# A change to a kernel

A Trainium2 kernel in Tile. Each change is traced through the code before it is run; then its result is given, and at the end why.

## The inputs

From the reference program:

~~~python
D_MODEL = 2048
BATCH = 1
SEQ = 256
DEPTH = 1
DEC_BATCH = 1
DEC_SEQ = 32
PAST_LEN = 128
CHUNK = 64
Q_BLOCK = 128
N_MEM = 256
EPS = 1e-6
NEG_INF = -1e30
GLA_HEADS = 4
GLA_DK = 128
GLA_DV = 256
GLA_GATE_RANK = 16
GLA_GATE_NORM = 16.0
DIFF_HEADS = 4
DIFF_DH = 64
DIFF_DV = 128
MEM_HEADS = 4
MEM_DH = 128
REL_BUCKETS = 32
REL_MAX_DIST = 128
D_FF = 5504
GLA_QK = GLA_HEADS * GLA_DK
GLA_V = GLA_HEADS * GLA_DV
DIFF_QK = DIFF_HEADS * 2 * DIFF_DH
DIFF_V = DIFF_HEADS * DIFF_DV
MEM_W = MEM_HEADS * MEM_DH
MIX_WIDTH = GLA_V + DIFF_V + MEM_W
SPLITS = (GLA_QK, GLA_QK, GLA_V, GLA_V, GLA_GATE_RANK, DIFF_QK, DIFF_QK, DIFF_V, MEM_W)
IN_WIDTH = GLA_QK * 2 + GLA_V * 2 + GLA_GATE_RANK + DIFF_QK * 2 + DIFF_V + MEM_W
kernel_name = 'hybrid_gla_diffattn_memory_macaron_step'
_first_inputs = setup_inputs
_narrow_inputs = setup_inputs
~~~

The reference program's inputs, by name, type and shape:

~~~text
x_prompt: float32 [1, 256, 2048]
x_sample: float32 [1, 32, 2048]
mem_prompt: float32 [1, 256, 2048]
cache_diff_k: float32 [1, 1, 128, 4, 128]
cache_diff_v: float32 [1, 1, 128, 4, 128]
state_gla: float32 [1, 1, 4, 128, 256]
cache_mem_k: float32 [1, 1, 256, 4, 128]
cache_mem_v: float32 [1, 1, 256, 4, 128]
rel_bias_table: float32 [32, 4]
norm_ffn1: float32 [1, 2048]
w_ffn1_in: float32 [1, 2048, 11008]
w_ffn1_out: float32 [1, 5504, 2048]
norm_mix: float32 [1, 2048]
w_in: float32 [1, 2048, 5136]
w_gla_g2: float32 [1, 16, 512]
b_gla_g: float32 [1, 512]
gla_out_norm: float32 [1, 256]
diff_q_norm: float32 [1, 64]
diff_k_norm: float32 [1, 64]
diff_lambda: float32 [1, 4, 64]
diff_out_norm: float32 [1, 128]
mem_norm: float32 [1, 2048]
w_mem_kv: float32 [1, 2048, 1024]
mem_q_norm: float32 [1, 128]
mem_k_norm: float32 [1, 128]
w_o: float32 [1, 2048, 2048]
norm_ffn2: float32 [1, 2048]
w_ffn2_in: float32 [1, 2048, 11008]
w_ffn2_out: float32 [1, 5504, 2048]
norm_final: float32 [1, 2048]
~~~

## The kernel

This version passes the check below.

~~~python
import math
from collections import deque
from contextlib import ExitStack
import concourse.bass as bass
import concourse.tile as tile
from concourse import mybir
from concourse.masks import make_identity
from concourse._compat import with_exitstack
F32 = mybir.dt.float32
F32R = mybir.dt.float32r
I32 = mybir.dt.int32
AF = mybir.ActivationFunctionType
ALU = mybir.AluOpType
AX = mybir.AxisListType
PSUM = bass.MemoryType.PSUM
DRAM = bass.MemoryType.DRAM
P = 128
NT = 288
D = 2048
KB = 16
NF = 43
EPS = 1e-6
NEG = -1e30
LAM0 = 0.8 - 0.6 * math.exp(-0.0)
TT = ((0, 128), (128, 128), (256, 32))
ACT_SET = "natural_log_exp_and_others"
C_GQ, C_GK, C_GV, C_GR, C_GLR, C_DQ, C_DK, C_DV, C_MQ = 0, 512, 1024, 2048, 3072, 3088, 3600, 4112, 4624
G_MEM, G_F1, G_MQ, G_MIX, G_F2, G_FIN, G_BG, G_GO, G_DO, G_DQ, G_N = 0, 16, 32, 33, 49, 65, 81, 85, 87, 88, 89
AHEAD = 3
@with_exitstack
def hybrid_step_kernel(
    ctx, tc,
    x_prompt, x_sample, mem_prompt, cache_diff_k, cache_diff_v, state_gla, cache_mem_k, cache_mem_v,
    rel_bias_table, norm_ffn1, w_ffn1_in, w_ffn1_out, norm_mix, w_in, w_gla_g2, b_gla_g, gla_out_norm,
    diff_q_norm, diff_k_norm, diff_lambda, diff_out_norm, mem_norm, w_mem_kv, mem_q_norm, mem_k_norm,
    w_o, norm_ffn2, w_ffn2_in, w_ffn2_out, norm_final, c_mats, c_onehot,
    y_prompt, y_sample, diff_k_prompt, diff_v_prompt, gla_state_prompt, mem_k_prompt, mem_v_prompt,
    diff_k_sample, diff_v_sample, gla_state_sample,
):
    nc = tc.nc
    pe, dve, act, sp = nc.tensor, nc.vector, nc.scalar, nc.sync
    def pool(name, bufs=1, **kw):
        return ctx.enter_context(tc.tile_pool(name=name, bufs=bufs, **kw))
    const = pool("const")
    wsp = pool("wsp", 3)
    wrp = pool("wrp", 4)
    c4p = pool("c4p", 6)
    sqp = pool("sqp", 2)
    smp = pool("smp", 14)
    psm = pool("psm", 2, space=PSUM)
    ps1 = pool("ps1", 2, space=PSUM)
    ps2 = pool("ps2", 1, space=PSUM)
    dram = pool("dram", 1, space=DRAM)
    def c4(name):
        return c4p.tile([P, 1024], F32, tag="c4", name=name)
    def s1(name):
        return ps1.tile([P, 512], F32, tag="s1", name=name)
    def s2(name):
        return ps2.tile([P, 2, 512], F32, tag="s2", name=name)
    def sm(name):
        return smp.tile([P, 32], F32, tag="sm", name=name)
    def sq2(name):
        return sqp.tile([P, 2, NT], F32, tag="sq", name=name)
    def mm(out, lhsT, rhs, start=True, stop=True):
        pe.matmul(out, lhsT, rhs, start=start, stop=stop)
    def tr(out, in_):
        k = in_.shape[0]
        pe.transpose(out, in_, ident[:k, :k])
    def tt(out, a, b, op):
        dve.tensor_tensor(out, a, b, op=op)
    def mul(out, a, b):
        dve.tensor_tensor(out, a, b, op=ALU.mult)
    def ts(out, a, s):
        dve.tensor_scalar(out, a, s, None, op0=ALU.mult)
    def stt(out, a, s, b, op0, op1):
        dve.scalar_tensor_tensor(out, a, s, b, op0=op0, op1=op1)
    def split(hi, lo, src):
        act.copy(hi, src)
        tt(lo, src, hi.bitcast(F32), ALU.subtract)
    def gscale(out, src, g):
        act.activation(out, src, AF.Copy, scale=g)
    def gsplit(hi, lo, src, g):
        gscale(hi, src, g)
        stt(lo, src, g, hi.bitcast(F32), ALU.mult, ALU.subtract)
    def exp_tables():
        act.preload_act_table_set(ACT_SET)
    chunks = []
    def add_group(w, r0, nks, cols, nc_):
        for nk in nks:
            chunks.append((w, r0, nk, cols, nc_))
            r0 += nk * P
    HALVES = ((0, 22), (22, 43))
    def kparts(n):
        return [4] * (n // 4) + ([n % 4] if n % 4 else [])
    def add_ffn(wi, wo):
        F = NF * P
        for a, b in HALVES:
            f = a
            while f < b:
                if f + 1 < b:
                    add_group(wi, 0, [4] * 4, [f * P], 256)
                    add_group(wi, 0, [4] * 4, [F + f * P], 256)
                    f += 2
                else:
                    add_group(wi, 0, [4] * 4, [f * P, F + f * P], 128)
                    f += 1
            for g in range(8):
                add_group(wo, a * P, kparts(b - a), [g * 256], 256)
    MIX = [(k, c, g) for k, c, n in (("dq", C_DQ, 2), ("dk", C_DK, 2), ("mq", C_MQ, 2), ("dv", C_DV, 2),
                                     ("gr", C_GR, 4), ("glr", C_GLR, 1), ("gk", C_GK, 2), ("gq", C_GQ, 2),
                                     ("gv", C_GV, 4)) for g in range(n)]
    for g in range(2):
        add_group(w_mem_kv[0], 0, [2] * 8, [g * 512], 512)
    add_ffn(w_ffn1_in[0], w_ffn1_out[0])
    for kind, c0, g in MIX:
        if kind == "glr":
            add_group(w_in[0], 0, [16], [c0], 16)
        else:
            add_group(w_in[0], 0, [4] * 4, [c0 + g * 256], 256)
    for r0 in (1024, 0):
        for g in range(8):
            add_group(w_o[0], r0, [4] * 2, [g * 256], 256)
    add_ffn(w_ffn2_in[0], w_ffn2_out[0])
    staged, halved = {}, {}
    nxt = [0, 0, 0]
    def load_chunk(i):
        w, r0, nk, cols, nc_ = chunks[i]
        t = wsp.tile([P, 1024], F32, tag="ws", name=f"ws{i}")
        n = nc_ * len(cols)
        v = t[:, :nk * n].rearrange("p (k c) -> p k c", c=n)
        for j, c0 in enumerate(cols):
            sp.dma_start(v[:, :, j * nc_:(j + 1) * nc_],
                         w[r0:r0 + nk * P, c0:c0 + nc_].rearrange("(k p) c -> p k c", p=P))
        staged[i] = t
    def split_chunk(i):
        w, r0, nk, cols, nc_ = chunks[i]
        n = nc_ * len(cols)
        t = staged.pop(i)
        wh = wrp.tile([P, 1024], F32R, tag="wh", name=f"wh{i}")
        wl = wrp.tile([P, 1024], F32R, tag="wl", name=f"wl{i}")
        split(wh[:, :n * nk], wl[:, :n * nk], t[:, :n * nk])
        halved[i] = tuple(a[:, :nk * n].rearrange("p (k c) -> p k c", c=n) for a in (wh, wl))
    def loads_to(i):
        while nxt[0] <= min(i, len(chunks) - 1):
            load_chunk(nxt[0])
            nxt[0] += 1
    def splits_to(i):
        while nxt[1] <= min(i, len(chunks) - 1):
            split_chunk(nxt[1])
            nxt[1] += 1
    def consume():
        i = nxt[2]
        nxt[2] += 1
        a = AHEAD if i >= 6 else 2
        splits_to(i + a)
        loads_to(i + a + 3)
        return chunks[i][2], halved.pop(i)
    class Thread:
        def __init__(self, lag):
            self.q, self.lag, self.ready = deque(), lag, 0
        def add(self, fn, mark=None, lag=None, delay=1, after=None):
            if not self.q:
                self.ready = max(self.ready, nxt[2] + delay)
            self.q.append((fn, mark, self.lag if lag is None else lag, after))
        def can(self):
            return self.q and self.ready <= nxt[2] and (self.q[0][3] is None or self.q[0][3] in done)
        def step(self):
            fn, mark, lag, after = self.q.popleft()
            if after:
                need(after)
            fn()
            self.ready = nxt[2] + lag
            if mark:
                done.add(mark)
        def pipe(self, steps, n, mark=None, lags=None):
            rounds = n + max(age for st in steps for _, age in st)
            for r in range(rounds):
                for k, st in enumerate(steps):
                    todo = [(fn, r - age) for fn, age in st if 0 <= r - age < n]
                    if todo:
                        self.add(lambda todo=todo: [fn(i) for fn, i in todo], lag=lags[k] if lags else None)
            if mark:
                self.add(lambda: None, mark)
    done = set()
    t_main, t_mem, t_diff, t_gla = threads = [Thread(1), Thread(2), Thread(2), Thread(2)]
    def side(most=2):
        for t in threads:
            if most and t.can():
                t.step()
                most -= 1
    def need(mark):
        while mark not in done:
            t = next(t for t in threads if any(x[1] == mark for x in t.q))
            t.step()
    def gemm(nchunk, xs, nblk=2):
        ps = psm.tile([P, 2, 512], F32, tag="m", name=f"m{nxt[2]}")
        k = 0
        for ci in range(nchunk):
            nk, (wh, wl) = consume()
            for part in range(2):
                for b in range(nblk):
                    cs = slice(b * P, (b + 1) * P)
                    o = ps[:, b, :NT]
                    for j in range(nk):
                        xh, xl = xs(k + j)
                        if part == 0:
                            mm(o, wh[:, j, cs], xh, ci == 0 and j == 0, False)
                            mm(o, wh[:, j, cs], xl, False, False)
                        else:
                            mm(o, wl[:, j, cs], xh, False, ci == nchunk - 1 and j == nk - 1)
            k += nk
            if ci < nchunk - 1:
                side()
        return ps
    fstack = [None]
    def open_ffn():
        st = ExitStack()
        fstack[0] = (st, st.enter_context(tc.tile_pool(name=f"h{nxt[2]}", bufs=1)),
                     st.enter_context(tc.tile_pool(name=f"ft{nxt[2]}", bufs=1)))
    def close_ffn():
        fstack[0][0].close()
    open_ffn()
    ft = fstack[0][2]
    gmem = ft.tile([16, P], F32, name="gmem")
    sp.dma_start(gmem, mem_norm.rearrange("o (r c) -> (o r) c", c=P))
    mems = {}
    def load_mem(j, parts=1):
        t = mems[j] = c4(f"mem{j}").rearrange("p (m c) -> p m c", c=512)
        src = mem_prompt[0, :, j * 512:(j + 1) * 512].rearrange("(m p) c -> p m c", p=P)
        n = 512 // parts
        for k in range(parts):
            cs = slice(k * n, (k + 1) * n)
            sp.dma_start(t[:, :, cs], src[:, :, cs])
            if parts > 1:
                loads_to(k)
    load_mem(0, 2)
    load_mem(1)
    loads_to(2)
    xtiles = {}
    def load_x(half, t):
        t0, n = TT[t]
        a = c4(f"x{half}{t}")
        src = x_prompt[0, t0:t0 + n] if t < 2 else x_sample[0]
        sp.dma_start(a[:n, :], src[:, half * 1024:(half + 1) * 1024])
        xtiles[half, t] = a
    garow = ft.tile([17, P], F32, name="garow")
    exp_tables()
    ident = const.tile([P, P], F32, name="ident")
    make_identity(nc, ident)
    ones = const.tile([P, P], F32, name="ones")
    dve.memset(ones, 1.0)
    x_res = const.tile([P, KB, NT], F32, name="x_res")
    uh = const.tile([P, KB, NT], F32R, name="uh")
    ul = const.tile([P, KB, NT], F32R, name="ul")
    acc = const.tile([P, NT], F32, name="acc")
    G = const.tile([P, G_N], F32, name="G")
    dkc = const.tile([P, 4, P], F32, name="dkc")
    dvc = const.tile([P, 512], F32, name="dvc")
    Bx = const.tile([P, 4, 384], F32, name="Bx")
    Bs = const.tile([P, 160], F32, name="Bs")
    lam = const.tile([P, 1], F32, name="lam")
    mkn = ft.tile([P, P], F32, name="mkn")
    gdk = const.tile([P, 64], F32, name="gdk")
    mats = const.tile([P, 544], F32, name="mats")
    bones, tri, smask = mats[:, 0:128], mats[:, 128:256], mats[:, 256:544]
    bcols = bones.rearrange("p (b c) -> p b c", c=64)[:, :, 0]
    def gcol(i):
        return G[:, i:i + 1]
    def rsq(out, src, n, rows=P, scale=1.0, tiles=None):
        w = src.shape[1]
        v, r, t = tiles or (sm(f"rs{k}")[:rows, :w] for k in range(3))
        dve.tensor_scalar(v, src, 1.0 / n, EPS, op0=ALU.mult, op1=ALU.add)
        act.activation(r, v, AF.Ln)
        act.activation(r, r, AF.Exp, scale=-0.5)
        mul(t, v, r)
        stt(t, t, -0.5 * scale, r, ALU.mult, ALU.mult)
        stt(out, t, 1.5 * scale, r, ALU.add, ALU.mult)
    def rsq_all(out, sums, v, n):
        ps = s1("sums")
        mm(ps[:, :NT], ones, sums)
        rsq(out, ps[:, :NT], n, tiles=(v, out, sums))
    T3 = (0, 128, 160)
    def tok_sums(ps, block):
        for t, t0 in enumerate(T3):
            mm(ps[:, t:t + 1], block[:, t0:t0 + P], ones[:, 0:1])
    fresh = [True]
    def prep_sq(i):
        sq = sq2("sq")
        act.activation(sq, x_res[:, 2 * i:2 * i + 2, :], AF.Square)
        if fresh[0]:
            tt(acc, sq[:, 0, :], sq[:, 1, :], ALU.add)
            fresh[0] = False
        else:
            for j in range(2):
                tt(acc, acc, sq[:, j, :], ALU.add)
    def prep_u(i, g0):
        for b in (2 * i, 2 * i + 1):
            gsplit(uh[:, b, :], ul[:, b, :], x_res[:, b, :], gcol(g0 + b))
    Rt = {}
    def later_R(name):
        def f():
            R = const.tile([P, NT], F32, tag="R", name=f"R_{name}")
            rsq_all(R, acc, sq2("rw")[:, 0, :], float(D))
            fresh[0] = True
            Rt[0] = R
        t_main.add(f, f"R_{name}")
    def Rb(n):
        return Rt[0].unsqueeze(1).to_broadcast([P, n, NT])
    hp = fstack[0][1]
    mTh = hp.tile([P, 22, NT], F32R, tag="hh", name="mTh").rearrange("p a t -> p (a t)")[:, :4096]
    mTl = hp.tile([P, 22, NT], F32R, tag="hl", name="mTl").rearrange("p a t -> p (a t)")[:, :4096]
    mTh = mTh.rearrange("p (k m) -> p k m", m=256)
    mTl = mTl.rearrange("p (k m) -> p k m", m=256)
    mss = sm("mss")
    mrs = sm("mrs")
    pt = s1("gT")
    tr(pt[:, :16], gmem)
    act.copy(G[:, :16], pt[:, :16])
    def mem_piece(i):
        j, q = divmod(i, 2)
        for k in range(2):
            kb = 2 * i + k
            ps = s1(f"mt{kb}")[:, :256]
            for m in range(2):
                tr(ps[:, m * P:(m + 1) * P], mems[j][:, m, (2 * q + k) * P:(2 * q + k + 1) * P])
            gsplit(mTh[:, kb, :], mTl[:, kb, :], ps, gcol(G_MEM + kb))
    def mem_squares(j):
        for m in range(2):
            act.activation(mems[j][:, m, :], mems[j][:, m, :], AF.Square, accum_out=mss[:, 4 * m + j:4 * m + j + 1])
    def gains_a():
        pt = s1("gT")
        tr(pt[:, :17], garow)
        act.copy(G[:, 16:33], pt[:, :17])
    def x_step(i):
        half, o = divmod(i, 4)
        ps = s2(f"xt{i}")
        for b in range(2):
            for t, (t0, n) in enumerate(TT):
                c = (2 * o + b) * P
                tr(ps[:, b, t0:t0 + n], xtiles[half, t][:n, c:c + P])
        act.copy(x_res[:, 2 * i:2 * i + 2, :], ps[:, :, :NT])
        prep_u(i, G_F1)
        prep_sq(i)
    mkT_p, mv_p = {}, {}
    def mem_group(g):
        ps = psm.tile([P, 2, 512], F32, tag="m", name=f"mm{g}")
        if g == 0:
            mem_piece(0)
            splits_to(0)
            loads_to(3)
            load_mem(2)
            mem_piece(1)
            splits_to(1)
            loads_to(4)
        for ci in range(8):
            nk, (wh, wl) = consume()
            for part in range(2):
                for m in range(2):
                    ms = slice(m * P, (m + 1) * P)
                    for j in range(nk):
                        k = 2 * ci + j
                        if part == 0:
                            mm(ps[:, m, :], mTh[:, k, ms], wh[:, j, :], k == 0, False)
                            mm(ps[:, m, :], mTl[:, k, ms], wh[:, j, :], False, False)
                        else:
                            mm(ps[:, m, :], mTh[:, k, ms], wl[:, j, :], False, k == 15)
            if g == 0:
                if ci < 6:
                    mem_piece(ci + 2)
                if ci % 2 == 0:
                    mem_squares(ci // 2)
                if ci == 0:
                    load_mem(3)
                for c, h, t in ((1, 0, 0), (2, 0, 1), (2, 0, 2), (3, 1, 0), (5, 1, 1), (6, 1, 2)):
                    if c == ci:
                        load_x(h, t)
                if ci == 3:
                    sp.dma_start(garow[0:16, :], norm_ffn1.rearrange("o (r c) -> (o r) c", c=P))
                    sp.dma_start(garow[16:17, :], mem_q_norm)
                if ci == 6:
                    t_main.add(gains_a)
                    for i in range(8):
                        t_main.add(lambda i=i: x_step(i), f"x{i}")
            if ci < 7:
                side()
        return ps
    def view(name):
        return c4(name).rearrange("p (m c) -> p m c", c=512)
    psk = mem_group(0)
    km = ft.tile([P, 2, 512], F32, tag="km", name="km")
    ks = sm("ks")
    km8 = km.rearrange("p m (h d) -> p (m h) d", d=P)
    def km_r():
        sp.dma_start(mkn, mem_k_norm.partition_broadcast(P))
        dve.reduce_sum(mrs[:, 0:2], mss[:, 0:8].rearrange("p (m j) -> p m j", j=4), axis=AX.X)
        rsq(mrs[:, 2:4], mrs[:, 0:2], float(D))
    def km_0():
        for m in range(2):
            ts(km[:, m, :], psk[:, m, :], mrs[:, 2 + m:3 + m])
    def km_a():
        s = ft.tile([P, 2, 512], F32, tag="kq", name="kq")
        act.activation(s, km, AF.Square)
        dve.reduce_sum(ks[:, 0:8], s.rearrange("p m (h d) -> p (m h) d", d=P), axis=AX.X)
        rsq(ks[:, 8:16], ks[:, 0:8], 128.0)
    def km_b():
        for j in range(8):
            stt(km8[:, j, :], km8[:, j, :], ks[:, 8 + j:9 + j], mkn, ALU.mult, ALU.mult)
        sp.dma_start(mem_k_prompt[0, 0].rearrange("(m p) h d -> p m (h d)", p=P), km)
    def km_c():
        mkT_p[0] = c4("mkT_p").rearrange("p (h m) -> p h m", m=256)
        for g in range(2):
            pv = s1(f"mkt{g}").rearrange("p (h m) -> p h m", m=256)
            for h in range(2):
                for m in range(2):
                    tr(pv[:, h, m * P:(m + 1) * P], km8[:, 4 * m + 2 * g + h, :])
            gscale(mkT_p[0][:, 2 * g:2 * g + 2, :], pv, gcol(G_MQ))
    side()
    t_mem.add(km_r, lag=3)
    t_mem.add(km_0)
    psv = mem_group(1)
    mv_p = view("mv_p")
    def mv_0():
        for m in range(2):
            ts(mv_p[:, m, :], psv[:, m, :], mrs[:, 2 + m:3 + m])
    def mv_1():
        sp.dma_start(mem_v_prompt[0, 0].rearrange("(m p) h d -> p m (h d)", p=P), mv_p)
    need("x7")
    mv_0()
    for f in (mv_1, km_a, km_b, km_c):
        t_mem.add(f, delay=6)
    later_R("ffn1")
    side()
    S = {}
    def lam_a():
        ld = S["ld"] = sq2("ld").rearrange("p a c -> p (a c)")[:, :256]
        sp.dma_start(ld, diff_lambda[0].rearrange("a d -> (a d)").unsqueeze(0).partition_broadcast(P))
        sp.dma_start(gdk, diff_k_norm.partition_broadcast(P))
        sp.dma_start(mats, c_mats[:, 128:672])
    def lam_b():
        l4 = S.pop("ld").rearrange("p (a b d) -> p a b d", a=2, b=2)
        pr = sq2("pr").rearrange("p a c -> p (a c)")[:, :128].rearrange("p (a d) -> p a d", d=64)
        mul(pr, l4[:, :, 0, :], l4[:, :, 1, :])
        lt = S["lt"] = sm("lt")
        dve.reduce_sum(lt[:, 0:2], pr, axis=AX.X)
        act.activation(lt[:, 2:4], lt[:, 0:2], AF.Exp)
        stt(lam, lt[:, 2:3], LAM0, lt[:, 3:4], ALU.add, ALU.subtract)
    def gains_b():
        a = S["grow"] = c4("grow")[:, :P]
        for r, n, src in ((G_MIX, 16, norm_mix), (G_F2, 16, norm_ffn2), (G_FIN, 16, norm_final), (G_BG, 4, b_gla_g),
                          (G_GO, 2, gla_out_norm), (G_DO, 1, diff_out_norm)):
            sp.dma_start(a[r - 33:r - 33 + n, :], src.rearrange("o (r c) -> (o r) c", c=P))
        for c in range(2):
            sp.dma_start(a[G_DQ - 33:G_DQ - 32, c * 64:(c + 1) * 64], diff_q_norm)
    def gains_c():
        pt = s1("gT")
        n = G_N - 33
        tr(pt[:, :n], S.pop("grow")[:n, :])
        act.copy(G[:, 33:], pt[:, :n])
        ts(gcol(G_DO), gcol(G_DO), 1.0 - LAM0)
    def mks_a():
        S["mks"] = view("mks")
        sp.dma_start(S["mks"], cache_mem_k[0, 0].rearrange("(m p) h d -> p m (h d)", p=P))
        S["mv_s"] = view("mv_s")
        sp.dma_start(S["mv_s"], cache_mem_v[0, 0].rearrange("(m p) h d -> p m (h d)", p=P))
    def mks_b(g):
        if g == 0:
            S["mkT_s"] = c4("mkT_s").rearrange("p (h m) -> p h m", m=256)
        pv = s1(f"mks{g}").rearrange("p (h m) -> p h m", m=256)
        for h in range(2):
            for m in range(2):
                tr(pv[:, h, m * P:(m + 1) * P], S["mks"][:, m, (2 * g + h) * P:(2 * g + h + 1) * P])
        gscale(S["mkT_s"][:, 2 * g:2 * g + 2, :], pv, gcol(G_MQ))
    def dks_a():
        S["dks"] = c4("dks")
        sp.dma_start(S["dks"][:, :512], cache_diff_k[0, 0].rearrange("p h d -> p (h d)"))
        sp.dma_start(dvc, cache_diff_v[0, 0].rearrange("p h d -> p (h d)"))
    def dks_b():
        pt_ = s1("dkst")
        for h in range(4):
            tr(pt_[:, h * P:(h + 1) * P], S["dks"][:, h * P:(h + 1) * P])
        gscale(dkc.rearrange("p h k -> p (h k)"), pt_, gcol(G_DQ))
    bias_d = dram.tile([4, 384], F32, name="bias_d")
    def bias_a():
        a = S["oh"] = c4("oh")
        sp.dma_start(a[:32, :384], c_onehot)
        sp.dma_start(a[:32, 384:388], rel_bias_table)
        sp.dma_start(a[:, 800:928], c_mats[:, 0:128])
    def bias_b():
        a = S["oh"]
        ps = s1("brow")
        mm(ps[:4, :384], a[:32, 384:388], a[:32, :384])
        act.copy(a[:4, 400:784], ps[:4, :384])
    def bias_c():
        sp.dma_start(bias_d, S["oh"][:4, 400:784])
    def bias_d_():
        a = S["hank"] = c4("hank").rearrange("p (h c) -> p h c", c=256)
        sp.dma_start(a, bass.AP(bias_d.tensor, bias_d.offset, [[1, P], [384, 4], [1, 256]]))
    def bias_e(g):
        pv = s1(f"bt{g}").rearrange("p (h c) -> p h c", c=256)
        for h in range(2):
            mm(pv[:, h, :], S["oh"][:, 800:928], S["hank"][:, 2 * g + h, :])
        act.copy(Bx[:, 2 * g:2 * g + 2, 128:384], pv)
    def bias_f():
        for h in range(4):
            sp.dma_start(Bs[32 * h:32 * h + 32, :], Bx[0:32, h, 128:288])
    def bias_g():
        dve.memset(Bx[0:64, :, 320:384], NEG)
        dve.tensor_copy(Bx[:, :, 0:128], Bx[:, :, 256:384])
    def wg2_a():
        S["wg2"] = c4("wg2")[:16, :512]
        sp.dma_start(S["wg2"], w_gla_g2[0])
    def s0_a():
        a = S["s0"] = c4("s0_s").rearrange("p (h e) -> p h e", e=256)
        sp.dma_start(a, state_gla[0, 0].rearrange("h d e -> d h e"))
    for f in (lam_a, lam_b, gains_b, gains_c, mks_a, lambda: mks_b(0), lambda: mks_b(1), dks_a, dks_b, bias_a, bias_b, bias_c, bias_d_,
              lambda: bias_e(0), lambda: bias_e(1), bias_f, bias_g):
        t_mem.add(f, lag=4)
    t_mem.add(wg2_a)
    t_mem.add(s0_a, "prep")
    def ffn(tag, mark, g_next, final=False):
        hp, fp = fstack[0][1], fstack[0][2]
        def ft(nm, bufs):
            return fp.tile([P, 2, NT], F32, tag=nm, bufs=bufs, name=f"{nm}_{tag}")
        def u(k):
            return uh[:, k, :], ul[:, k, :]
        for half, (a, b) in enumerate(HALVES):
            hh = hp.tile([P, 22, NT], F32R, tag="hh", name=f"hh{tag}{half}")
            hl = hp.tile([P, 22, NT], F32R, tag="hl", name=f"hl{tag}{half}")
            f = a
            while f < b:
                pair = f + 1 < b
                n = 2 if pair else 1
                ps = gemm(4, u)
                need(mark)
                gs = ft("gs", 1)[:, :n]
                sg = ft("sg", 2)[:, :n]
                mul(gs, ps[:, :n, :NT], Rb(n))
                act.activation(gs, gs, AF.Silu)
                mul(sg, gs, Rb(n))
                if pair:
                    side()
                    ps = gemm(4, u)
                    up = ps[:, :2, :NT]
                else:
                    up = ps[:, 1:2, :NT]
                hm = ft("hm", 1)[:, :n]
                mul(hm, up, sg)
                split(hh[:, f - a:f - a + n, :], hl[:, f - a:f - a + n, :], hm)
                f += n
                if f == NF:
                    exp_tables()
                side()
            for g in range(8):
                ps = gemm(len(kparts(b - a)), lambda k: (hh[:, k, :], hl[:, k, :]))
                xs = x_res[:, 2 * g:2 * g + 2, :]
                if final and half == 1 and g == 7:
                    sq = sq2("sql")
                    last_sq.append(sq)
                    for j in range(2):
                        stt(xs[:, j, :], ps[:, j, :NT], 0.5, xs[:, j, :], ALU.mult, ALU.add)
                        act.activation(sq[:, j, :], xs[:, j, :], AF.Square)
                else:
                    stt(xs, ps[:, :, :NT], 0.5, xs, ALU.mult, ALU.add)
                if half == 1:
                    if final:
                        final_pair(g)
                    else:
                        prep_sq(g)
                        prep_u(g, g_next)
                side()
    ffn("a", "R_ffn1", G_MIX)
    need("prep")
    close_ffn()
    mstack = ExitStack()
    t4p = mstack.enter_context(tc.tile_pool(name="t4p", bufs=8))
    mxp = mstack.enter_context(tc.tile_pool(name="mxp", bufs=1))
    tlp = mstack.enter_context(tc.tile_pool(name="tlp", bufs=2))
    ttp = mstack.enter_context(tc.tile_pool(name="ttp", bufs=3))
    def t4(name, dt=F32):
        return t4p.tile([P, 4, NT], dt, tag="t4", name=name)
    def tL(name):
        return tlp.tile([P, 768], F32, tag="tL", name=name)
    def tT(name):
        return ttp.tile([P, 512], F32, tag="tT", name=name)
    cdh = mxp.tile([P, 8, NT], F32R, name="cdh")
    cdl = mxp.tile([P, 8, NT], F32R, name="cdl")
    aTs = [mxp.tile([P, NT], F32, name=f"aT{i}") for i in range(2)]
    for a in aTs:
        dve.memset(a, 0.0)
    dec = mxp.tile([P, 4, 5], F32, name="dec")
    junk = mxp.tile([P, P], F32, name="junk")
    glr = mxp.tile([16, NT], F32, name="glr")
    rsm = mxp.tile([P, 9], F32, name="rsm")
    rsd = mxp.tile([P, 18], F32, name="rsd")
    osum = mxp.tile([P, 18], F32, name="osum")
    M = {}
    MS = 128 ** -0.5
    def head_sums(thread, key, rhs, n, w, out, scale):
        st = {}
        def a(g):
            if g == 0:
                st["sq"] = {}
            sq = st["sq"][g] = sq2("hsq")
            act.activation(sq, M[key][:, 2 * g:2 * g + 2, :], AF.Square)
        def b():
            ps = s1(f"hs_{key}")
            for g in range(2):
                for j in range(2):
                    h = 2 * g + j
                    for t in range(2):
                        c = (t * 4 + h) * w
                        mm(ps[:, c:c + w], st["sq"][g][:, j, t * P:(t + 1) * P], rhs)
                    mm(ps[32 * h:32 * h + 32, 8 * w:9 * w], st["sq"][g][:, j, 256:288], rhs)
            rsq(out, ps[:, 0:9 * w], n, scale=scale)
        thread.add(lambda: (a(0), a(1)))
        thread.add(b)
    def mem_a(i):
        st = M["mem", i] = {}
        q = M["mq"]
        ps = s2("msc")
        if i < 4:
            for b in range(2):
                mm(ps[:, b, :256], q[:, i, b * P:(b + 1) * P], mkT_p[0][:, i, :])
            st["s"], st["rs"] = ps[:, :, :256], rsm[:, 0:8].rearrange("p (t h) -> p t h", h=4)[:, :, i]
        else:
            for h in range(4):
                mm(ps[32 * h:32 * h + 32, 0, :256], q[:, h, 256:288], S["mkT_s"][:, h, :])
            st["s"], st["rs"] = ps[:, 0:1, :256], rsm[:, 8:9]
    def mem_e(i):
        st = M["mem", i]
        sv, rs = st["s"], st["rs"]
        n = sv.shape[1]
        p = st["p"] = tT("mp")[:, :256 * n].rearrange("p (a m) -> p a m", m=256)
        m = st["m"] = sm("mx")
        dve.reduce_max(m[:, 0:n], sv, axis=AX.X)
        stt(m[:, 2:2 + n], m[:, 0:n], -1.0, rs, ALU.mult, ALU.mult)
        for q in range(n):
            act.activation(p[:, q, :], sv[:, q, :], AF.Exp, bias=m[:, 2 + q:3 + q], scale=rs[:, q:q + 1],
                           accum_out=m[:, 4 + q:5 + q])
    def mem_n(i):
        st = M["mem", i]
        m, p = st["m"], st["p"]
        n = p.shape[1]
        dve.reciprocal(m[:, 6:6 + n], m[:, 4:4 + n])
        for q in range(n):
            ts(p[:, q, :], p[:, q, :], m[:, 6 + q:7 + q])
    def mem_b(i):
        st = M["mem", i]
        n = 2 if i < 4 else 1
        pt_ = s1("mpT")[:, :256 * n]
        pv = pt_.rearrange("p (b q) -> p b q", b=2)
        for mb in range(2):
            for b in range(n):
                tr(pv[:, mb, b * P:(b + 1) * P], st["p"][:, b, mb * P:(mb + 1) * P])
        pT = tT("mpTs")[:, :256 * n]
        act.copy(pT, pt_)
        st["pT"] = pT.rearrange("p (b q) -> p b q", b=2)
    def mem_c(i):
        pT = M.pop(("mem", i))["pT"]
        ps = s1("mo")
        if i < 4:
            for mb in range(2):
                mm(ps[:, :256], mv_p[:, mb, i * P:(i + 1) * P], pT[:, mb, :], mb == 0, mb == 1)
            split(cdh[:, 4 + i, 0:256], cdl[:, 4 + i, 0:256], ps[:, :256])
        else:
            for h in range(4):
                for mb in range(2):
                    mm(ps[:, 32 * h:32 * h + 32], S["mv_s"][:, mb, h * P:(h + 1) * P],
                       pT[:, mb, 32 * h:32 * h + 32], mb == 0, mb == 1)
            split(cdh[:, 4:8, 256:288], cdl[:, 4:8, 256:288], ps[:, :128].rearrange("p (h q) -> p h q", q=32))
    DS = 64 ** -0.5
    def dk_a(t):
        t0, n = TT[t]
        st = M["dkt", t] = {}
        ps = st["ps"] = s1("dkt")
        for h in range(4):
            tr(ps[:n, h * P:(h + 1) * P], M["dk"][:, h, t0:t0 + n])
        sq = tT("dkq")
        act.activation(sq[:n, :], ps[:n, :], AF.Square)
        s = sm("dks")
        dve.reduce_sum(s[:n, 0:8], sq[:n, :].rearrange("p (g d) -> p g d", d=64), axis=AX.X)
        rsq(s[:n, 8:16], s[:n, 0:8], 64.0, rows=n)
        o = st["o"] = tT("dko")
        ov = o[:n, :].rearrange("p (g d) -> p g d", d=64)
        mul(ov, ps[:n, :].rearrange("p (g d) -> p g d", d=64), s[:n, 8:16].unsqueeze(2).to_broadcast([n, 8, 64]))
        mul(ov, ov, gdk[:n, :].unsqueeze(1).to_broadcast([n, 8, 64]))
    def dk_b(t):
        t0, n = TT[t]
        o = M.pop(("dkt", t))["o"]
        dst = diff_k_prompt[0, 0, t0:t0 + n] if t < 2 else diff_k_sample[0, 0]
        sp.dma_start(dst.rearrange("p h d -> p (h d)"), o[:n, :])
        pv = s1("dkb").rearrange("p (h k) -> p h k", k=P)
        for h in range(4):
            tr(pv[:, h, :n], o[:n, h * P:(h + 1) * P])
        gscale(M["dk"][:, :, t0:t0 + n], pv[:, :, :n], gcol(G_DQ))
    def dv_a(t):
        t0, n = TT[t]
        if t == 0:
            M["dvt"] = mxp.tile([P, 3, 512], F32, tag="tk", name="dvt")
        ps = s1("dvt")
        for h in range(4):
            tr(ps[:n, h * P:(h + 1) * P], M["dv"][:, h, t0:t0 + n])
        act.copy(M["dvt"][:n, t, :], ps[:n, :])
    def dv_out():
        sp.dma_start(diff_v_prompt[0, 0].rearrange("(t p) h d -> p t (h d)", p=P), M["dvt"][:, 0:2, :])
        sp.dma_start(diff_v_sample[0, 0].rearrange("p h d -> p (h d)"), M["dvt"][:32, 2, :])
    SEG_P, SEG_S = ((0, 128), (128, 384)), ((0, 160),)
    def diff_a(i):
        st = M["diff", i] = {}
        q, k = M["dq"], M["dk"]
        ps = st["s"] = s2("dsc")
        for c in range(2):
            r = slice(64 * c, 64 * c + 64)
            if i < 4:
                mm(ps[:, c, 0:128], q[r, i, 0:128], k[r, i, 0:128])
                mm(ps[:, c, 128:384], q[r, i, 128:256], k[r, i, 0:256])
                continue
            for h in range(4):
                o = slice(32 * h, 32 * h + 32)
                mm(ps[o, c, 0:128], q[r, h, 256:288], dkc[r, h, :])
                mm(ps[o, c, 128:160], q[r, h, 256:288], k[r, h, 256:288])
    def diff_s(i):
        st = M["diff", i]
        ps = st["s"]
        L = st["L"] = tL("dL")[:, :768 if i < 4 else 320].rearrange("p (c k) -> p c k", c=2)
        m = st["m"] = sm("dm")
        segs = SEG_P if i < 4 else SEG_S
        bias = Bx[:, i, :] if i < 4 else Bs
        ns = len(segs)
        mv = m[:, 0:2 * ns].rearrange("p (c s) -> p c s", s=ns)
        for j, (c0, c1) in enumerate(segs):
            for c in range(2):
                k = j * 8 + i * 2 + c if i < 4 else 16 + c
                stt(L[:, c, c0:c1], ps[:, c, c0:c1], rsd[:, k:k + 1], bias[:, c0:c1], ALU.mult, ALU.add)
            dve.reduce_max(mv[:, :, j:j + 1], L[:, :, c0:c1], axis=AX.X)
        ts(m[:, 4:4 + 2 * ns], m[:, 0:2 * ns], -1.0)
    def diff_e(i):
        st = M["diff", i]
        L, m, segs = st["L"], st["m"], SEG_P if i < 4 else SEG_S
        ns = len(segs)
        for j, (c0, c1) in enumerate(segs):
            for c in range(2):
                k = c * ns + j
                act.activation(L[:, c, c0:c1], L[:, c, c0:c1], AF.Exp, bias=m[:, 4 + k:5 + k],
                               accum_out=m[:, 8 + k:9 + k])
    def diff_n(i):
        st = M["diff", i]
        L, m, segs = st["L"], st["m"], SEG_P if i < 4 else SEG_S
        ns = len(segs)
        dve.reciprocal(m[:, 12:12 + 2 * ns], m[:, 8:8 + 2 * ns])
        ts(m[:, 12 + ns:12 + 2 * ns], m[:, 12 + ns:12 + 2 * ns], lam[:, 0:1])
        for j, (c0, c1) in enumerate(segs):
            ts(L[:, 1, c0:c1], L[:, 1, c0:c1], m[:, 12 + ns + j:13 + ns + j])
            stt(L[:, 0, c0:c1], L[:, 0, c0:c1], m[:, 12 + j:13 + j], L[:, 1, c0:c1], ALU.mult, ALU.subtract)
    def diff_b(i):
        st = M["diff", i]
        a = st["L"][:, 0, :]
        pt_ = s1("daT")
        aT = tT("daTs")
        if i < 4:
            for j in range(3):
                tr(pt_[:, j * P:(j + 1) * P], a[:, j * P:(j + 1) * P])
            act.copy(aT[:, :384], pt_[:, :384])
        else:
            tr(pt_[:, 0:128], a[:, 0:128])
            tr(pt_[:32, 128:256], a[:, 128:160])
            act.copy(aT[:, :128], pt_[:, :128])
            act.copy(aT[:32, 128:256], pt_[:32, 128:256])
        st["aT"] = aT
    def diff_c(i):
        aT = M.pop(("diff", i))["aT"]
        dvt = M["dvt"]
        ps = s1("do").rearrange("p (t d) -> p t d", d=P)
        if i == 0:
            M["od"] = t4("od").rearrange("p a t -> p (a t)").rearrange("p (j d) -> p j d", d=P)
        od = M["od"]
        if i < 4:
            cs = slice(i * P, (i + 1) * P)
            mm(ps[:, 0, :], aT[:, 0:128], dvt[:, 0, cs])
            mm(ps[:, 1, :], aT[:, 128:256], dvt[:, 0, cs], True, False)
            mm(ps[:, 1, :], aT[:, 256:384], dvt[:, 1, cs], False, True)
            js = (i, 4 + i)
        else:
            for h in range(4):
                cs = slice(h * P, (h + 1) * P)
                o = slice(32 * h, 32 * h + 32)
                mm(ps[o, 0, :], aT[:, o], dvc[:, cs], True, False)
                mm(ps[o, 0, :], aT[:32, 128 + 32 * h:160 + 32 * h], dvt[:32, 2, cs], False, True)
            js = (8,)
        for t, j in enumerate(js):
            act.copy(od[:, j, :], ps[:, t, :])
            act.activation(junk, ps[:, t, :], AF.Square, accum_out=osum[:, j:j + 1])
    def od_a():
        od = M["od"]
        rsq(osum[:, 9:18], osum[:, 0:9], 128.0)
        mul(od, od, osum[:, 9:18].unsqueeze(2).to_broadcast([P, 9, P]))
    def od_b(g):
        od = M["od"]
        ps = s1("odt")
        if g < 2:
            for j in range(2):
                for t in range(2):
                    tr(ps[:, (2 * j + t) * P:(2 * j + t + 1) * P], od[:, 4 * t + 2 * g + j, :])
            hs = slice(2 * g, 2 * g + 2)
            gsplit(cdh[:, hs, 0:256], cdl[:, hs, 0:256], ps.rearrange("p (h q) -> p h q", q=256), gcol(G_DO))
        else:
            tr(ps[:, :P], od[:, 8, :])
            gsplit(cdh[:, 0:4, 256:288], cdl[:, 0:4, 256:288], ps[:, :P].rearrange("p (h q) -> p h q", q=32),
                   gcol(G_DO))
    def gla_z(hp_):
        if hp_ == 0:
            M["GB"] = t4("GB")
        ps = s2("gz")
        for j in range(2):
            h = 2 * hp_ + j
            mm(ps[:, j, :NT], S["wg2"][:, h * P:(h + 1) * P], glr)
        for j in range(2):
            h = 2 * hp_ + j
            dve.tensor_scalar(M["GB"][:, h, :], ps[:, j, :NT], gcol(G_BG + h), None, op0=ALU.add)
    def gla_g1():
        s, gb = t4("S"), M["GB"]
        M["S"] = s
        act.activation(s, gb, AF.Abs)
        act.activation(s, s, AF.Exp, scale=-1.0)
    def gla_g2():
        s, gb = M["S"], M["GB"]
        act.activation(s, s, AF.Ln, bias=1.0)
        stt(gb, gb, 0.0, s, ALU.min, ALU.subtract)
    def gla_g3():
        s, gb = M["S"], M["GB"]
        for h in range(4):
            dve.tensor_tensor_scan(s[:, h, :], smask, gb[:, h, :], 0.0, op0=ALU.mult, op1=ALU.add)
        act.activation(gb, s, AF.Exp, scale=1.0 / 16.0)
    def gla_g4():
        gb = M["GB"]
        dve.tensor_copy(dec[:, :, 0:4], gb[:, :, 0:256].rearrange("p h (c t) -> p h c t", t=64)[:, :, :, 63])
        dve.tensor_copy(dec[:, :, 4:5], gb[:, :, 287:288])
    def gla_k1(g):
        s = M["S"][:, 2 * g:2 * g + 2, :]
        e = M["E3", g] = sq2("E3")
        for h in range(2):
            b = s[:, h, 0:256].rearrange("p (c t) -> p c t", t=64)
            tt(e[:, h, 0:256].rearrange("p (c t) -> p c t", t=64),
               b[:, :, 63:64].to_broadcast([P, 4, 64]), b, ALU.subtract)
        tt(e[:, :, 256:288], s[:, :, 287:288].to_broadcast([P, 2, 32]), s[:, :, 256:288], ALU.subtract)
        act.activation(e, e, AF.Exp, scale=1.0 / 16.0)
        act.activation(s, s, AF.Exp, scale=-1.0 / 16.0)
    def gla_k2(g):
        s, k = M["S"][:, 2 * g:2 * g + 2, :], M["gk"][:, 2 * g:2 * g + 2, :]
        mul(s, s, k)
        mul(k, k, M.pop(("E3", g)))
    def gla_kdt(t):
        t0, n = TT[t]
        if t == 0:
            M["kdt"] = mxp.tile([P, 3, 512], F32, tag="tk", name="kdt")
        ps = s1("kdt")
        for h in range(4):
            tr(ps[:n, h * P:(h + 1) * P], M["gk"][:, h, t0:t0 + n])
        act.copy(M["kdt"][:n, t, :], ps[:n, :])
    def gla_v(h):
        raw = M.pop(("gv", h))
        hs = slice(h * 256, (h + 1) * 256)
        ps = s1("gvt")
        for t in range(2):
            for b in range(2):
                tr(ps[:, t * 256 + b * P:t * 256 + (b + 1) * P], raw[:, b, t * P:(t + 1) * P])
        for t in range(2):
            act.copy(M["gvt"][t][:, hs], ps[:, t * 256:(t + 1) * 256])
        ps = s1("gvts")
        for b in range(2):
            tr(ps[:32, b * P:(b + 1) * P], raw[:, b, 256:288])
        act.copy(M["gvt"][2][:32, hs], ps[:32, :256])
    def gla_A(h):
        ke, qe = M["S"], M["GB"]
        ps = s1("gA")
        for t, (t0, n) in enumerate(TT):
            mm(ps[:n, t0:t0 + n], ke[:, h, t0:t0 + n], qe[:, h, t0:t0 + n])
        aT = aTs[h % 2]
        for t in range(2):
            ts_ = slice(t * P, (t + 1) * P)
            dve.copy_predicated(aT[:, ts_], tri.bitcast(I32), ps[:, ts_])
        dve.copy_predicated(aT[:32, 256:288], tri[:32, 0:32].bitcast(I32), ps[:32, 256:288])
        kdt, gvt = M["kdt"], M["gvt"]
        pe_ = s1("gKe")
        for c in (0, 2):
            mm(pe_[:, 128 * c:128 * c + 256], kdt[0:64, c // 2, h * P:(h + 1) * P],
               gvt[c // 2][0:64, h * 256:(h + 1) * 256])
        st = M["st", h] = c4("st").rearrange("p (c e) -> p c e", e=256)
        act.copy(st[:, 0, :], pe_[:, 0:256])
        act.copy(st[:, 2, :], pe_[:, 256:512])
    def gla_B(h):
        st = M["st", h]
        kdt, gvt = M["kdt"], M["gvt"]
        pb = s2("gKo")
        po, pS = pb[:, 0, :], pb[:, 1, :]
        for c in (1, 3):
            mm(po[:, 128 * (c - 1):128 * (c - 1) + 256], kdt[64:128, c // 2, h * P:(h + 1) * P],
               gvt[c // 2][64:128, h * 256:(h + 1) * 256])
        mm(pS[:, :256], kdt[0:32, 2, h * P:(h + 1) * P], gvt[2][0:32, h * 256:(h + 1) * 256])
        stt(st[:, 1, :], st[:, 0, :], dec[:, h, 1:2], po[:, 0:256], ALU.mult, ALU.add)
        stt(st[:, 2, :], st[:, 1, :], dec[:, h, 2:3], st[:, 2, :], ALU.mult, ALU.add)
        stt(st[:, 3, :], st[:, 2, :], dec[:, h, 3:4], po[:, 256:512], ALU.mult, ALU.add)
        ss = M["ss", h] = tT("gss")
        stt(ss[:, :256], S["s0"][:, h, :], dec[:, h, 4:5], pS[:, :256], ALU.mult, ALU.add)
    def gla_C(h):
        st = M.pop(("st", h))
        aT, qe, gvt, s0 = aTs[h % 2], M["GB"], M["gvt"], S["s0"]
        sp.dma_start(gla_state_prompt[0, 0, h], st[:, 3, :])
        sp.dma_start(gla_state_sample[0, 0, h], M.pop(("ss", h))[:, :256])
        ps = s2("go")
        for b in range(2):
            vs = slice(h * 256 + b * P, h * 256 + (b + 1) * P)
            es = slice(b * P, (b + 1) * P)
            mm(ps[:, b, 0:128], gvt[0][:, vs], aT[:, 0:128], True, False)
            mm(ps[:, b, 64:128], st[:, 0, es], qe[:, h, 64:128], False, True)
            mm(ps[:, b, 128:256], gvt[1][:, vs], aT[:, 128:256], True, False)
            mm(ps[:, b, 128:192], st[:, 1, es], qe[:, h, 128:192], False, False)
            mm(ps[:, b, 192:256], st[:, 2, es], qe[:, h, 192:256], False, True)
            mm(ps[:, b, 256:288], gvt[2][0:32, vs], aT[0:32, 256:288], True, False)
            mm(ps[:, b, 256:288], s0[:, h, es], qe[:, h, 256:288], False, True)
        if h % 2 == 0:
            M["O", h // 2] = t4("O")
        O = M["O", h // 2][:, 2 * (h % 2):2 * (h % 2) + 2, :]
        dve.tensor_copy(O, ps[:, :, :NT])
        sq = M["gsq", h] = sq2("gsq")
        act.activation(sq, ps[:, :, :NT], AF.Square)
        tt(sq[:, 0, :], sq[:, 0, :], sq[:, 1, :], ALU.add)
    def silu_r():
        for r in M["sgr"]:
            act.activation(r, r, AF.Silu)
        exp_tables()
    def gla_D(h):
        sq = M.pop(("gsq", h))
        O = M["O", h // 2][:, 2 * (h % 2):2 * (h % 2) + 2, :]
        r = M["gr", h] = tT("gr")[:, :NT]
        rsq_all(r, sq[:, 0, :], sq[:, 1, :], 256.0)
        mul(O, O, M["sgr"][h // 2][:, 2 * (h % 2):2 * (h % 2) + 2, :])
    def gla_E(h):
        r = M.pop(("gr", h))
        if h % 2 == 0:
            M["cat", h // 2] = (t4("gch", F32R), t4("gcl", F32R))
        for b in range(2):
            o = M["O", h // 2][:, 2 * (h % 2) + b, :]
            stt(o, o, gcol(G_GO + b), r, ALU.mult, ALU.mult)
        js = slice(2 * (h % 2), 2 * (h % 2) + 2)
        ch, cl = M["cat", h // 2]
        split(ch[:, js, :], cl[:, js, :], M["O", h // 2][:, js, :])
    later_R("mix")
    def u(k):
        return uh[:, k, :], ul[:, k, :]
    for kind, c0, g in MIX:
        if kind == "glr":
            ps = psm.tile([P, 2, 512], F32, tag="m", name="mglr")
            nk, (wh, wl) = consume()
            for j in range(nk):
                o = ps[:16, 0, :NT]
                mm(o, wh[:, j, :], uh[:, j, :], j == 0, False)
                mm(o, wh[:, j, :], ul[:, j, :], False, False)
                mm(o, wl[:, j, :], uh[:, j, :], False, j == nk - 1)
            mul(glr, ps[:16, 0, :NT], Rt[0][:16, :])
            for f in (lambda: gla_z(0), lambda: gla_z(1), gla_g1, gla_g2):
                t_gla.add(f)
            t_gla.add(gla_g3, "E1")
            t_gla.add(gla_g4)
            side()
            continue
        ps = gemm(4, u)
        need("R_mix")
        pv = ps[:, :, :NT]
        if kind in ("mq", "dq", "dk", "dv", "gk"):
            if g == 0:
                M[kind] = t4(kind)
            mul(M[kind][:, 2 * g:2 * g + 2, :], pv, Rb(2))
        if kind == "gr":
            if g % 2 == 0:
                M.setdefault("sgr", []).append(t4("sgr"))
            raw = M["sgr"][g // 2][:, 2 * (g % 2):2 * (g % 2) + 2, :]
            mul(raw, pv, Rb(2))
        elif kind == "gk" and g == 1:
            for j in range(2):
                t_gla.add(lambda j=j: gla_k1(j))
                t_gla.add(lambda j=j: gla_k2(j), lag=1)
        elif kind == "mq" and g == 1:
            head_sums(t_mem, "mq", ones[:, 0:1], 128.0, 1, rsm, MS)
            t_mem.pipe([[(mem_a, 0), (mem_c, 2), (mem_b, 1), (mem_e, 0)], [(mem_n, 0)]], 5, "mem", lags=(1, 2))
        elif kind == "dq" and g == 1:
            head_sums(t_diff, "dq", bcols, 64.0, 2, rsd, DS)
        elif kind == "dk" and g == 1:
            t_diff.pipe([[(dk_b, 1), (dk_a, 0)]], 3)
        elif kind == "dv" and g == 1:
            for t in range(3):
                t_diff.add(lambda t=t: dv_a(t), lag=1)
            t_diff.pipe([[(diff_a, 0), (diff_c, 2), (diff_b, 1), (diff_s, 0)], [(diff_e, 0)], [(diff_n, 0)]], 5,
                        lags=(1, 1, 2))
            t_diff.add(dv_out, lag=1)
            t_diff.add(od_a)
            for k in range(3):
                t_diff.add(lambda k=k: od_b(k), "diff" if k == 2 else None, lag=1)
        elif kind == "gq":
            need("E1")
            raw = sq2("gqraw")
            mul(raw, pv, Rb(2))
            qe = M["GB"][:, 2 * g:2 * g + 2, :]
            stt(qe, raw, 128 ** -0.5, qe, ALU.mult, ALU.mult)
        elif kind == "gv":
            if g == 0:
                need("mem")
                M["gvt"] = [c4(f"gvt{t}") for t in range(3)]
            raw = M["gv", g] = sq2("gvraw")
            mul(raw, pv, Rb(2))
            def f0(g=g):
                gla_v(g)
                if g:
                    gla_D(g - 1)
            def f1(g=g):
                gla_A(g)
                if g:
                    gla_E(g - 1)
            t_gla.add(f0, lag=1)
            if g == 0:
                for t in range(3):
                    t_gla.add(lambda t=t: gla_kdt(t), lag=1, after="diff")
                t_gla.add(silu_r, lag=0)
            t_gla.add(f1, lag=1)
            t_gla.add(lambda g=g: gla_B(g), lag=1)
            t_gla.add(lambda g=g: gla_C(g), lag=1)
            if g == 3:
                t_gla.add(lambda: gla_D(3), delay=2)
                t_gla.add(lambda: gla_E(3), "gla")
        side()
    for half in range(2):
        if half == 1:
            need("gla")
        for g in range(8):
            if half == 0:
                ps = gemm(2, lambda k: (cdh[:, k, :], cdl[:, k, :]))
            else:
                ps = gemm(2, lambda k: tuple(a[:, k % 4, :] for a in M["cat", k // 4]))
            xs = x_res[:, 2 * g:2 * g + 2, :]
            tt(xs, xs, ps[:, :, :NT], ALU.add)
            if half == 1:
                prep_sq(g)
                prep_u(g, G_F2)
            side()
    mstack.close()
    later_R("ffn2")
    open_ffn()
    Y = {}
    last_sq = []
    def final_pair(g):
        if not Y:
            for t in range(3):
                for hf in range(2):
                    Y[t, hf] = c4(f"y{t}{hf}")
        xp = x_res[:, 2 * g:2 * g + 2, :]
        xg = fstack[0][2].tile([P, 2, NT], F32, tag="sg", bufs=2, name="xg")
        for b in range(2):
            ts(xg[:, b, :], xp[:, b, :], gcol(G_FIN + 2 * g + b))
        if g < 7:
            prep_sq(g)
        hf, c0 = divmod(g * 256, 1024)
        def f():
            ps = s1("yt")
            for t in range(2):
                for b in range(2):
                    tr(ps[:, t * 256 + b * P:t * 256 + (b + 1) * P], xg[:, b, t * P:(t + 1) * P])
            for t in range(2):
                act.copy(Y[t, hf][:, c0:c0 + 256], ps[:, t * 256:(t + 1) * 256])
            ps = s1("yts")
            for b in range(2):
                tr(ps[:, b * P:(b + 1) * P], xg[:, b, 160:288])
            act.copy(Y[2, hf][96:128, c0:c0 + 256], ps[96:128, :256])
        t_main.add(f, f"y{g}", delay=2)
        if g == 6:
            def f7():
                ps = s1("yss0")
                tok_sums(ps, acc)
                act.copy(yr[:, 4:7], ps[:, 0:3])
            t_main.add(f7)
    yr = sm("yr")
    ffn("b", "R_ffn2", None, final=True)
    ps = s1("yss")
    for j in range(2):
        for t, t0 in enumerate(T3):
            mm(ps[:, 4 * j + t:4 * j + t + 1], last_sq[0][:, j, t0:t0 + P], ones[:, 0:1])
    tt(yr[:, 8:11], ps[:, 0:3], yr[:, 4:7], ALU.add)
    tt(yr[:, 8:11], ps[:, 4:7], yr[:, 8:11], ALU.add)
    rsq(yr[:, 0:3], yr[:, 8:11], float(D))
    need("y7")
    for k, (hf, t, parts) in enumerate(((0, 0, 2), (0, 1, 1), (0, 2, 1), (1, 2, 1), (1, 0, 1), (1, 1, 1))):
        rows = slice(0, P) if t < 2 else slice(96, P)
        dst = y_prompt[0, t * P:(t + 1) * P] if t < 2 else y_sample[0]
        n = 1024 // parts
        for c in range(0, 1024, n):
            y = Y[t, hf][rows, c:c + n]
            if k % 2 == 0:
                ts(y, y, yr[rows, t:t + 1])
            else:
                gscale(y, y, yr[rows, t:t + 1])
            sp.dma_start(dst[:, hf * 1024 + c:hf * 1024 + c + n], y)
    close_ffn()
_INS = ['x_prompt', 'x_sample', 'mem_prompt', 'cache_diff_k', 'cache_diff_v', 'state_gla', 'cache_mem_k',
        'cache_mem_v', 'rel_bias_table', 'norm_ffn1', 'w_ffn1_in', 'w_ffn1_out', 'norm_mix', 'w_in', 'w_gla_g2',
        'b_gla_g', 'gla_out_norm', 'diff_q_norm', 'diff_k_norm', 'diff_lambda', 'diff_out_norm', 'mem_norm',
        'w_mem_kv', 'mem_q_norm', 'mem_k_norm', 'w_o', 'norm_ffn2', 'w_ffn2_in', 'w_ffn2_out', 'norm_final']
_OUTS = [(1, 256, 2048), (1, 32, 2048), (1, 1, 256, 4, 128), (1, 1, 256, 4, 128), (1, 1, 4, 128, 256),
         (1, 1, 256, 4, 128), (1, 1, 256, 4, 128), (1, 1, 32, 4, 128), (1, 1, 32, 4, 128), (1, 1, 4, 128, 256)]
def _bucket(rel):
    n = abs(rel)
    b = n
    if n >= 8:
        b = 8 + sum(n >= e for e in (12, 16, 23, 32, 46, 64, 91))
    return b + (16 if rel > 0 else 0)
def _consts():
    import numpy as _np
    m = _np.zeros((128, 672), _np.float32)
    oh = _np.zeros((32, 384), _np.float32)
    for p in range(128):
        m[p, 127 - p] = 1.0
        c = p // 64
        m[p, 128 + 64 * c:192 + 64 * c] = 1.0
        m[p, 256 + p:256 + 64 * (c + 1)] = 1.0
    m[:, 384:672] = 1.0
    for c in (0, 64, 128, 192, 256):
        m[:, 384 + c] = 0.0
    for i in range(383):
        oh[_bucket(i - 255), i] = 1.0
    return m, oh
def kernel(**inputs):
    import numpy as _np
    import concourse.bacc as _bacc
    import concourse.tile as _tile
    from concourse import mybir as _mybir
    from concourse.bass_utils import run_bass_kernel_spmd as _run
    nc = _bacc.Bacc("TRN2", target_bir_lowering=False, num_devices=1, dynamic_dma_scratch_size=1024)
    arrays, args = {}, []
    given = [(name, _np.ascontiguousarray(inputs[name])) for name in _INS]
    for name, a in given + list(zip(("c_mats", "c_onehot"), _consts())):
        arrays[f"in_{name}_dram"] = a
        args.append(nc.dram_tensor(f"in_{name}_dram", a.shape, _mybir.dt.from_np(a.dtype), kind="ExternalInput").ap())
    for i, shape in enumerate(_OUTS):
        args.append(nc.dram_tensor(f"out_{i}_dram", shape, _mybir.dt.float32, kind="ExternalOutput").ap())
    with _tile.TileContext(nc) as tc:
        with tc.manual_schedule():
            hybrid_step_kernel(tc, *args)
    r = _run(nc, [arrays], core_ids=[0])
    return tuple(r.results[0][f"out_{i}_dram"] for i in range(len(_OUTS)))
~~~

## The check

Each version is built for the chip and then run in the instruction-level simulator with its race detector on. The run must end, and the outputs must be finite and agree with the reference within bounds. A version can fail by a data race, a semaphore race, a deadlock, NaN or inf, wrong values, a read of memory that it has not written, or a refusal by the build. The simulator fills memory that was never written with NaN and refuses most reads of bytes that still belong to an earlier tile. Tile gives a tile its slot at its first write; tiles of one tag take their slots in the order in which the code first writes them, while other ready work may be reordered; a deadlock over slots is found when the kernel is built. The race detector takes semaphore waits and drains, with what follows from them, as order. Queue order serves between TensorE's matmuls and transposes, except in the row-tile case below; on another engine it does not order a compute instruction's write after an earlier compute instruction's read, whatever the distance. It also counts as data races, when nothing orders them, two engines on one PSUM bank and 32-partition quadrant, reads included; two matmuls from different row tiles of one tiling mode into one bank and quadrant; and two Pool instructions in which different Q7 cores both read or both write the same 16 partitions, the cores being counted from each operand's start partition. A wait on an engine's compute instruction covers its earlier compute instructions. Most reads of SBUF or PSUM bytes last written under another tensor's name are refused, padding included.

## Change 1, to the kernel above

~~~diff
--- before.py
+++ after.py
@@ -921,9 +921,9 @@
         if h % 2 == 0:
             M["O", h // 2] = t4("O")
         O = M["O", h // 2][:, 2 * (h % 2):2 * (h % 2) + 2, :]
-        dve.tensor_copy(O, ps[:, :, :NT])
         sq = M["gsq", h] = sq2("gsq")
         act.activation(sq, ps[:, :, :NT], AF.Square)
+        act.copy(O, ps[:, :, :NT])
         tt(sq[:, 0, :], sq[:, 0, :], sq[:, 1, :], ALU.add)
     def silu_r():
         for r in M["sgr"]:
@@ -1005,13 +1005,14 @@
         elif kind == "gv":
             if g == 0:
                 need("mem")
+                need("diff")
                 M["gvt"] = [c4(f"gvt{t}") for t in range(3)]
-            raw = M["gv", g] = sq2("gvraw")
+            raw = M["gv", g] = tL("gvraw")[:, :2 * NT].rearrange("p (b t) -> p b t", t=NT)
             mul(raw, pv, Rb(2))
             def f0(g=g):
-                gla_v(g)
                 if g:
                     gla_D(g - 1)
+                gla_v(g)
             def f1(g=g):
                 gla_A(g)
                 if g:
~~~

### Trace

1. The hunks.
- Hunk 1, `gla_C`: the VectorE copy of `ps` (tag `s2`, two PSUM banks) into `O` (tag `t4`) becomes `act.copy`, placed after the `Square` into `sq`.
- Hunk 2a: `need("diff")` is added at gv g=0 and drains `t_diff` before `gvt` is created.
- Hunk 2b: `gvraw` moves from tag `sq` (`sqp`, 2 slots) to tag `tL` (`tlp`, 2 slots, [128, 768]), viewed as [128, 2, 288].
- Hunk 2c: in `f0`, `gla_D(g - 1)` now precedes `gla_v(g)`.

2. Hunk 1 operands. ScalarE reads fp32 PSUM and writes fp32 SBUF, which is legal. The matmuls write columns 0:128, 128:256 and 256:288 of both banks, so `ps[:, :, :NT]` is fully written. Both readers of `ps` are now on ScalarE, which removes a two-engine pairing on one bank. `tt(sq...)` reads the Square's output and `mul(O, O, ...)` in `gla_D` reads the copy's output. Both are tracked tile dependencies, so Tile places waits. `O` has its first write in the same function as before.

3. Hunk 2b shape. 2 × 288 = 576 ≤ 768 columns, contiguous, with no pool growth. `mul(raw, pv, Rb(2))` writes all 576, and `gla_v` reads `raw[:, b, 0:288]` only. No padding is read.

4. The other user of `tL` is `dL` in `diff_s`, read by `diff_b`. `need("diff")` traces all of these before gvraw0 is written. Can the drain itself block? `t_diff` entries carry no `after`. PSUM `s2`: `dsc` is written and read inside one step (`diff_a` … `diff_s`), as are `gz`, `gKo` and `go`. `need("mem")` has already finished `msc`. No tile is left open across steps.

5. Tag `t4`, 8 slots, during the drain. Written so far: dq, dk, mq, dv, sgr×2, GB, S, gk, which makes 9, with `od` as a tenth. `mq` is released by "mem", `dv` by `dv_a`, and `dq` and `dk` by `diff_a(4)`. `od` is first written in `diff_c(0)`, after `dv_a(2)`. If it falls inside the new drain, mq and dv are free and 7 tiles are live, so it takes the eighth slot. Otherwise its order is unchanged. O0 then finds dq, dk and od free.

6. Can gvraw(g+2) be written before `gla_v(g)` is traced? Let N be `nxt[2]` after the gv0 gemm. `side(most=2)` visits main, mem, diff, gla. With mem and diff drained and `t_main` empty, gla steps once per call when ready. Each `gemm(4)` gives three calls, plus the trailing `side()` at a new count. Suppose the queue is empty at N: `ready` = N+1.
- N+1: f0(0). N+2, N+3, N+4: kdt0..2. raw1 is written at N+4, before the trailing side.
- N+5: silu_r. N+6: f1(0). N+7: B(0). raw2 is written at N+8, taking the slot freed by `gla_v(0)`. C(0) follows at N+8.
- N+9: f0(1). N+10: f1(1). N+11: B(1). raw3 is written at N+12, taking the slot freed by `gla_v(1)`.

7. The margin is 3 steps for raw3 and 7 for raw2. Is there a backlog at N? gla's earlier work is z0, z1, g1, g2, g3, g4 at lag 2 from N−16, then k1, k2, k1, k2 added at N−8.
- If gla is not starved, the first six run at N−15 to N−5. k1(0) follows at N−3, k2(0) at N−1, k1(1) at N and k2(1) at N+2.
- That shifts f0(0) to N+3 and f0(1) to N+11, still before raw3 at N+12.
- Starvation needs two earlier threads ready on one call. `t_main` is empty, so both mem and diff must be ready.
- mem has 15 steps starting near N−41 at 1–2 counts each, and ends around N−20, before glr.
- `need("E1")` at N−4 bounds the lag further. The margin is thin but holds.

8. Tag `sq` now loses gvraw, which eases pressure. gsq(h) is written in C(h) and freed by `gla_D(h)` in f0(h+1), so one tile is live. E3 is freed in the next gla step, before any gsq.

9. Hunk 2c. `gla_D(g-1)` needs gsq, O and silu'd `sgr`. C(g−1) and `silu_r` precede it in the queue. It takes s1 "sums", whose readers are inside `rsq_all`. `gla_v` then takes two s1 tiles in turn, each read by copies traced before the next reuse. In `tT` (3 slots), gss is freed in C and gr is held until E, which leaves spare slots. `gla_D` and `gla_v` share no data, so values are unchanged.

10. Tag `c4`: `gvt` is first written in `gla_v(0)`, after "mem" freed mkT_p, mv_p, mkT_s and mv_s. `wg2` is freed by `gla_z`. Live tiles are s0, three gvt and one st, 5 of 6 slots.

11. No fault was found. The riskiest new access is the write of gvraw3 into a two-slot `tL`, which needs `gla_v(1)` traced first. `need("diff")` closes it by clearing `dL` and leaving gla the only active thread, with f0(1) landing by N+11. A slot deadlock remains the residual risk if the backlog is longer than counted. The version is expected to pass.

Verdict before the run: it passes the check (chance of passing: 80 in 100).

### Result

The version passed the check.

## Why change 1 passed

A near version deadlocked:

~~~text
DeadlockException: Deadlock detected!
Tile gsq_12011 (needed by I-12012, InstActivation from kernel.py::925) is waiting for a slot of tag 'sq' of pool 'sqp' (bufs=2); all of that tag's slots are held by gvraw_11837, gvraw_11991.
Tile ws367_12020 (needed by I-12021, InstDMACopy from kernel.py::132) is waiting for a slot of tag 'ws' of pool 'wsp' (bufs=3); all of that tag's slots are held by ws364_11883, ws365_11926, ws366_11965.
If the tiles on a line above must be live at the same time, raise bufs= for their tag or give some of them another tag.
  line 1143, in kernel: with _tile.TileContext(nc) as tc:
~~~

From that version to this one:

~~~diff
--- before.py
+++ after.py
@@ -1006,6 +1006,7 @@
             if g == 0:
                 need("mem")
+                need("diff")
                 M["gvt"] = [c4(f"gvt{t}") for t in range(3)]
-            raw = M["gv", g] = sq2("gvraw")
+            raw = M["gv", g] = tL("gvraw")[:, :2 * NT].rearrange("p (b t) -> p b t", t=NT)
             mul(raw, pv, Rb(2))
             def f0(g=g):
~~~

The weak place is the slot that holds `gvraw` between its write after a gv gemm and its reader `gla_v(g)`, queued later on `t_gla`. The near version kept `raw = M["gv", g] = sq2("gvraw")`. The message names the cycle: `gsq_12011`, the `Square` in `gla_C`, waits for tag 'sq' (bufs=2), held by `gvraw_11837` and `gvraw_11991`. The older one is freed only by `gla_v` in the next `f0`, queued behind `gla_C`. With `gla_D(g - 1)` ahead of `gla_v(g)`, `f0` also needs that `gsq` first. The `ws367_12020` line likely follows from the stall. The build found this, so no program existed.

The rule comes from the message and the code: tiles of one tag live together must fit `bufs`. This version writes `tL("gvraw")[:, :2 * NT]`, leaving `gsq` alone in 'sq'. `need("diff")` guarantees that every `dL` reader is traced first (by the count of `side()` calls `t_diff` has already ended at N−6), so both `tL` slots serve `gvraw`; gvraw g+2 needs only `gla_v(g)` traced earlier. Each line alone: not run.

The original kernel also had `sq2("gvraw")`. There `gla_v(g)` came first in `f0` and `O` was copied by `dve.tensor_copy`. Which of these protected it is not run.

On a chip. No chip run of this version is shown, and a pass in the simulator leaves that open.

The trace in hindsight. Steps 6–8 decided it. By step 6's own count, gvraw1 and gvraw2 are both live at `gla_C(0)`, the near version's cycle had they stayed in 'sq'; step 8 said only "eases pressure".

Step 6 holds. One `side()` per count, the trailing one at N+4, gives f0(0) at N+1, kdt0..2 at N+2, N+3, N+4, then silu_r at N+5, f1(0) at N+6 and B(0) at N+7. `silu_r` has `lag=0`, yet each `side()` steps a thread once, so these stand. Step 5's "takes the eighth slot" also holds under its condition: dq, dk, sgr×2, GB, S, gk make 7. False: step 7's counts, which are four too late because they leave out the gv0 gemm. The glr steps are added at N−20, k1 and k2 at N−12, the mem steps at N−45, and `need("E1")` is first called at N−8. k2(1) runs at N−2, so gla's queue is empty at N: f0(0) stays at N+1, f0(1) at N+9, and the margin for raw3 is 3 steps. Step 11 gives `need("diff")` too much credit: by this count it finds `t_diff` already empty.

Step 7's mem finish "around N−20" was an estimate; the count gives N−23, still before glr. The pass settles the backlog doubt for this build.

To carry over. When deferred steps are reordered or a tile changes tag in a two-slot pool, list the tiles of that tag live at each first write and confirm that the reader freeing a slot is traced before the write that needs it.
